# A change to a kernel

A Trainium2 kernel in Tile for eight cores. Each change is traced through the code before it is run; then its result is given, and at the end why.

## The inputs

From the reference program:

~~~python
D_MODEL = 1024
BATCH = 1
SEQ = 512
DEPTH = 1
CHUNK = 64
PLE_DIM = 256
HEAD_DIM = 64
SWA_HEADS = 8
SWA_KV_HEADS = 2
SWA_GROUP = SWA_HEADS // SWA_KV_HEADS
WINDOW = 128
SWA_BLOCK = WINDOW
FOX_HEADS = 8
FOX_BLOCK = 128
D_FF = 4 * D_MODEL
N_BRANCH = 2
RMS_EPS = 1e-6
SWA_Q = SWA_HEADS * HEAD_DIM
SWA_KV = SWA_KV_HEADS * HEAD_DIM
FOX_W = FOX_HEADS * HEAD_DIM
GATE_W = N_BRANCH * D_MODEL
SPLIT_POINTS = tuple(np.cumsum([SWA_Q, SWA_KV, SWA_KV, FOX_W, FOX_W, FOX_W, FOX_HEADS]).tolist())
D_IN = SPLIT_POINTS[-1] + GATE_W
kernel_name = "hybrid_swa_sink_fox_gated_block"
_drawn_inputs = setup_float32
def setup_float32(seed: int = 0) -> dict:
    key = jax.random.key(0)
    ks = jax.random.split(key, 18)
    def dense(k, fan_in, fan_out):
        return jax.random.normal(k, (DEPTH, fan_in, fan_out), jnp.float32) * fan_in ** -0.5
    def gain(k, shape):
        return 1.0 + 0.02 * jax.random.normal(k, shape, jnp.float32)
    return {
        "x": jax.random.normal(ks[0], (BATCH, SEQ, D_MODEL), jnp.float32),
        "p": jax.random.normal(ks[1], (DEPTH, BATCH, SEQ, PLE_DIM), jnp.float32),
        "g_mix": gain(ks[2], (DEPTH, D_MODEL)),
        "w_in": dense(ks[3], D_MODEL, D_IN),
        "b_forget": 3.0 + 0.5 * jax.random.normal(ks[4], (DEPTH, FOX_HEADS), jnp.float32),
        "swa_sinks": 0.5 * jax.random.normal(ks[5], (DEPTH, SWA_HEADS), jnp.float32),
        "w_br_swa": dense(ks[6], SWA_Q, D_MODEL),
        "w_br_fox": dense(ks[7], FOX_W, D_MODEL),
        "w_mix_out": dense(ks[8], D_MODEL, D_MODEL),
        "g_mlp": gain(ks[9], (DEPTH, D_MODEL)),
        "w_ff1": dense(ks[10], D_MODEL, D_FF),
        "w_ff2": dense(ks[11], D_FF, D_MODEL),
        "g_ple": gain(ks[12], (DEPTH, D_MODEL)),
        "w_ple_gate": dense(ks[13], D_MODEL, D_MODEL),
        "w_ple_proj": dense(ks[14], PLE_DIM, D_MODEL),
        "g_final": gain(ks[15], (D_MODEL,)),
    }
def setup_float32(seed=0):
    import zlib
    import numpy as np
    out = dict(_drawn_inputs(seed))
    spreads = {}
    factors = {'g_mix': 7.913,
     'swa_sinks': 8.0,
     'g_mlp': 9.432,
     'g_ple': 200.0,
     'g_final': 23.847,
     'p': 8.0,
     'w_ple_gate': 8.0,
     'w_ple_proj': 8.0}
    for name, (base, spread) in spreads.items():
        noise = np.random.default_rng([zlib.crc32(name.encode()), seed]).standard_normal(out[name].shape)
        drawn = base * np.exp(spread * noise) if base else spread * noise
        out[name] = __import__('jax').numpy.asarray(drawn.astype(out[name].dtype))
    for name, factor in factors.items():
        out[name] = (out[name] * factor).astype(out[name].dtype)
    return out
def setup_inputs():
    return {k: jnp.asarray(v).astype(jnp.bfloat16) for k, v in setup_float32(0).items()}
~~~

## The kernel

This version passes the check below.

~~~python
import concourse.bass as bass
from concourse import mybir
from concourse.libnrt import PhysicalAddress, get_dma_mask_from_physical, logical_to_physical_core_id
from concourse.masks import make_identity
BF = mybir.dt.bfloat16
F16 = mybir.dt.float16
F32 = mybir.dt.float32
AF = mybir.ActivationFunctionType
ALU = mybir.AluOpType
AX = mybir.AxisListType
ET = mybir.EngineType
ALL8 = ("core_a", "core_b", "hbm")
GROUPS = [list(range(8))]
EPS = 1e-6
NEG = -1e30
LNEXP = "natural_log_exp_and_others"
SIGM = "sigmoid_and_others"
def input_shard_spec():
    return {
        "p": (None, None, ALL8, None),
        "x": (None, ALL8, None),
        "b_forget": (None, ALL8),
        "swa_sinks": (None, ALL8),
        "w_ff1": (None, None, ALL8),
        "w_ff2": (None, ALL8, None),
    }
def kernel(tc, ins, outs):
    nc = tc.nc
    with (
        tc.sbuf_pool(name="sb", bufs=1) as sb,
        tc.sbuf_pool(name="wk", bufs=3) as wk,
        tc.psum_pool(name="ps", bufs=1) as pp,
        tc.manual_schedule(engines={ET.PE, ET.Activation, ET.DVE, ET.SP}),
    ):
        body(tc, nc, ins, outs[0], sb, wk, pp)
def body(tc, nc, ins, out, sb, wk, pp):
    V, S, G, T, D = nc.vector, nc.scalar, nc.gpsimd, nc.tensor, nc.sync
    def psA(name, dt=F32, shape=(128, 512)):
        return pp.tile(list(shape), dt, name=name, tag="A", bufs=4)
    def psB(name, dt=F32, shape=(128, 512)):
        return pp.tile(list(shape), dt, name=name, tag="B", bufs=2)
    def psC(name, dt=F32, shape=(128, 512)):
        return pp.tile(list(shape), dt, name=name, tag="C", bufs=2)
    def after(later, earlier):
        tc.add_manual_dep(later.ins, earlier.ins.name,
                          mybir.DependencyInfo(mybir.DependencyClass.Sync, mybir.DependencyReason.DATA),
                          reason="order of loads")
        return later
    S.preload_act_table_set(LNEXP)
    xo = sb.tile([64, 1024], BF, name="xo")
    S.dma_start(out=xo[:], in_=ins["x"][0])
    w_in = ins["w_in"][0].rearrange("(k p) n -> p k n", p=128)
    wf8 = sb.tile([128, 8, 8], BF, name="wf8")
    S.dma_start(out=wf8[:], in_=w_in[:, :, 2304:2312])
    graw = sb.tile([8, 4, 128], BF, name="graw")
    gnames = ("g_mix", "g_mlp", "g_ple", "g_final")
    def load_g(i):
        src = ins[gnames[i]][:] if i == 3 else ins[gnames[i]][0]
        return (S if i == 0 else D).dma_start(out=graw[:, i, :], in_=src.rearrange("(k p) -> k p", p=128))
    load_g(0)
    bfo = sb.tile([128, 1], BF, name="bfo")
    S.dma_start(out=bfo[:], in_=ins["b_forget"][:, :].to_broadcast([128, 1]))
    wbr = sb.tile([128, 8, 1024], BF, name="wbr", tag="big16")
    def load_br(h):
        D.dma_start(out=wbr[0:64, h:h + 2, :], in_=ins["w_br_swa"][0, h * 64:(h + 2) * 64].rearrange("(h d) n -> d h n", d=64))
        D.dma_start(out=wbr[64:128, h:h + 2, :], in_=ins["w_br_fox"][0, h * 64:(h + 2) * 64].rearrange("(h d) n -> d h n", d=64))
    pid = D.partition_id()
    QA, QB, KA, KB = (sb.tile([128, 512], F16, name=nm) for nm in ("QA", "QB", "KA", "KB"))
    sph = sb.tile([128, 4, 128], F16, name="sph")
    vz = sb.tile([128, 4, 3, 64], F16, name="vz")
    sinkc = sb.tile([128, 1], BF, name="sinkc")
    wq = sb.tile([128, 8, 128], BF, name="wq")
    wkk = sb.tile([128, 8, 128], BF, name="wkk")
    wv = sb.tile([128, 8, 128], BF, name="wv")
    wf = sb.tile([128, 8, 1], BF, name="wf")
    wg = sb.tile([128, 8, 256], BF, name="wg")
    kv = (pid // 4) * 64
    D.dma_start(out=wq[:, :, 0:64], in_=w_in[:, :, bass.ds(pid * 64, 64)])
    D.dma_start(out=wq[:, :, 64:128], in_=w_in[:, :, bass.ds(pid * 64 + 768, 64)])
    D.dma_start(out=wkk[:, :, 0:64], in_=w_in[:, :, bass.ds(kv + 512, 64)])
    D.dma_start(out=wkk[:, :, 64:128], in_=w_in[:, :, bass.ds(pid * 64 + 1280, 64)])
    zero = sb.tile([128, 512], BF, name="zero")
    V.memset(zero[:], 0.0)
    slopes = sb.tile([128, 8], F32, name="slopes")
    for h in range(8):
        V.memset(slopes[:, h:h + 1], 2.0 ** (-(h + 1)))
    islopes = sb.tile([128, 8], F32, name="islopes")
    for h in range(8):
        V.memset(islopes[:, h:h + 1], 2.0 ** (h + 1))
    pid_s = S.partition_id()
    myslope = sb.tile([128, 1], F32, name="myslope")
    S.copy(myslope[:], slopes[:, bass.ds(pid_s, 1)])
    myislope = sb.tile([128, 1], F32, name="myislope")
    S.copy(myislope[:], islopes[:, bass.ds(pid_s, 1)])
    onesb = sb.tile([128, 128], BF, name="onesb")
    V.memset(onesb[:], 1.0)
    eps = sb.tile([128, 1], F32, name="eps")
    V.memset(eps[:], EPS)
    ramp = sb.tile([128, 32], BF, name="ramp")
    V.tensor_tensor_scan(ramp[:], onesb[:, 0:32], zero[:, 0:32], 0.0, op0=ALU.add, op1=ALU.add)
    rampT = sb.tile([128, 32], BF, name="rampT")
    V.transpose(rampT[:], ramp[:])
    idb = sb.tile([128, 128], BF, name="idb")
    V.memset(idb[:], 0.0)
    for i in range(4):
        r = slice(32 * i, 32 * i + 32)
        V.tensor_tensor(idb[r, r], ramp[r, :], rampT[r, :], op=ALU.is_equal)
    def warm(n, w=512, ps=None):
        t = (ps or psB)("warm")
        for _ in range(n):
            T.matmul(t[:, 0:w], zero[:, 0:128], zero[:, 0:w], start=True, stop=True)
    warm(40, 64)
    xops = [psA("xops", BF, (128, 4, 64)) for _ in range(2)]
    for k in range(8):
        T.transpose(xops[k // 4][:, k % 4, :], xo[:, k * 128:(k + 1) * 128], idb[0:64, 0:64])
    gps = psC("gps", BF, (128, 4, 8))
    gT = sb.tile([128, 32], F32, name="gT")
    T.transpose(gps[:, 0, :], graw[:, 0, :], idb[0:8, 0:8])
    V.tensor_copy(gT[:, 0:8], gps[:, 0, :])
    def gB(i, k0, k1, w=64):
        return gT[:, 8 * i + k0:8 * i + k1].unsqueeze(2).to_broadcast([128, k1 - k0, w])
    def rstd_tail(sp, nm):
        ln = sb.tile([128, 64], F32, name="ln" + nm)
        S.activation(ln[:], sp[:], AF.Ln, bias=eps[:], scale=1.0 / 1024)
        r = sb.tile([128, 64], F32, name="r" + nm)
        S.activation(r[:], ln[:], AF.Exp, scale=-0.5)
        return r
    def stat_mm(sp, sq, k0, k1):
        for k in range(k0, k1):
            T.matmul(sp[:], onesb[:], sq[:, k, :], start=k == 0, stop=k == 7)
    H = ((0, 4), (4, 8))
    UA = ((0, 1), (1, 2), (2, 4), (4, 6), (6, 8))
    PIECES = ((0, 1), (1, 3), (3, 8))
    def norm_mul(nm, hg, r, pieces):
        u = []
        for i, (a, b) in enumerate(pieces):
            t = sb.tile([128, b - a, 64], F16, name=f"{nm}{i}")
            last = V.tensor_tensor(t[:], hg[:, a:b, :], r[:].unsqueeze(1).to_broadcast([128, b - a, 64]), op=ALU.mult)
            u.append(t)
        return u, last
    def gather_u(u, nm, tag, pieces):
        res = []
        for i, (a, b) in enumerate(pieces):
            t = sb.tile([128, b - a, 8, 64], F16, name=f"{nm}{i}", tag=f"{tag}{i}")
            with tc.collective(replica_groups=GROUPS, shared_outs=[t[:]], sems=1, stream=f"{nm}{i}") as cc:
                (recv,) = cc.sems
                inc = cc.remote_dma_broadcast_einops(t[:], u[i][:], remote_sem=recv, repeat="R p k f -> S p k R f")
                cc.wait_inc(recv, inc, acquire=[t[:]])
            res += [t[:, k] for k in range(b - a)]
        return res
    sq1 = sb.tile([128, 8, 64], BF, name="sq1")
    xg = sb.tile([128, 8, 64], F32, name="xg")
    ssp1 = psC("ssp1", F32, (128, 64))
    for i, (a, b) in enumerate(H):
        S.activation(sq1[:, a:b], xops[i][:], AF.Square)
        V.tensor_tensor(xg[:, a:b], xops[i][:], gB(0, a, b), op=ALU.mult)
        warm(1 if i else 3, 128)
        stat_mm(ssp1, sq1, a, b)
    r1 = rstd_tail(ssp1, "1")
    S.copy(wf[:], wf8[:, :, bass.ds(pid_s, 1)])
    xT = sb.tile([128, 8, 64], BF, name="xT")
    for i, (a, b) in enumerate(H):
        S.copy(xT[:, a:b], xops[i][:])
    u1, last_u1 = norm_mul("u1", xg, r1, UA)
    warm(20, 128)
    ua = gather_u(u1, "ua", "ua", UA)
    def load_w(t, ap, k0, k1, dep=None):
        r = ap.rearrange("(k p) n -> p k n", p=128)
        i = D.dma_start(out=t[:, k0:k1, :], in_=r[:, k0:k1, :])
        if dep is not None:
            after(i, dep)
    after(D.dma_start(out=wv[:, :, 0:64], in_=w_in[:, :, bass.ds(kv + 640, 64)]), last_u1)
    D.dma_start(out=wv[:, :, 64:128], in_=w_in[:, :, bass.ds(pid * 64 + 1792, 64)])
    D.dma_start(out=sinkc[:], in_=ins["swa_sinks"][:, :].to_broadcast([128, 1]))
    for i in range(2):
        D.dma_start(out=wg[:, i * 4:i * 4 + 4, :], in_=w_in[:, i * 4:i * 4 + 4, bass.ds(pid * 256 + 2312, 256)])
    for i in range(1, 4):
        load_g(i)
    po = sb.tile([64, 256], BF, name="po")
    D.dma_start(out=po[:], in_=ins["p"][0, 0])
    for h in range(0, 8, 2):
        load_br(h)
    wmix = sb.tile([128, 8, 1024], BF, name="wmix")
    for k in range(0, 5):
        load_w(wmix, ins["w_mix_out"][0], k, k + 1)
    tri = sb.tile([128, 512], F16, name="tri")
    G.memset(tri[:], 1.0)
    G.affine_select(out=tri[:], in_=tri[:], compare_op=ALU.is_ge, fill=0.0, base=0,
                    pattern=[[1, 512]], channel_multiplier=-1)
    cmask = sb.tile([128, 128], BF, name="cmask")
    G.memset(cmask[:], 0.0)
    G.affine_select(out=cmask[:], in_=cmask[:], compare_op=ALU.is_ge, fill=NEG, base=0,
                    pattern=[[-1, 128]], channel_multiplier=1)
    dist = sb.tile([128, 256], F32, name="dist")
    G.iota(dist[:], [[-1, 256]], base=128, channel_multiplier=1, allow_small_or_imprecise_dtypes=True)
    idh = sb.tile([128, 128], F16, name="idh")
    V.tensor_copy(idh[:], idb[:])
    idq = sb.tile([128, 128], F16, name="idq")
    V.tensor_scalar(idq[:], idb[:], 1.0 / 256, None, op0=ALU.mult)
    dmask = sb.tile([128, 257], BF, name="dmask")
    V.scalar_tensor_tensor(dmask[:, 0:256], dist[:], -1.0, dist[:], op0=ALU.mult, op1=ALU.min)
    V.memset(dmask[0:64, 192:256], NEG)
    V.memset(dmask[64:128, 0:64], NEG)
    dslope = sb.tile([128, 128], BF, name="dslope")
    V.tensor_scalar(dslope[:], idb[:], myslope[:], None, op0=ALU.mult)
    losel = sb.tile([64, 1], F32, name="losel")
    V.memset(losel[:], 0.0)
    V.memset(losel[0:2, :], -1.0)
    V.memset(losel[0:1, :], 0.0)
    V.memset(sph[:], 0.0)
    G.memset(QB[0:64, :], 0.0)
    G.memset(QB[0:3, :], 1.0)
    G.memset(QA[64:128, :], 0.0)
    G.memset(KA[64:128, :], 0.0)
    G.memset(vz[:, :, 1, :], 0.0)
    LAND = ((1, 2), (2, 3), (3, 5), (5, 7), (7, 8))
    land = [sb.tile([64, b - a, 1024], BF, name=f"land{a}") for a, b in LAND]
    for t in land:
        G.memset(t[:], 0.0)
    qp = psA("qp")
    kp = psA("kp")
    def qk_mm(w, p, k0, k1):
        for k in range(k0, k1):
            T.matmul(p[:], w[:, k, :], ua[k], start=k == 0, stop=k == 7)
    def f_mm():
        for t in range(4):
            for k in range(8):
                T.matmul(fps[:, t:t + 1], ua[k][:, 2 * t:2 * t + 2, :], wf[:, k, :], start=k == 0, stop=k == 7)
    vps = {}
    def v_mm(i):
        p = psB("vps", F32, (128, 2, 128))
        for t in range(2):
            for k in range(8):
                T.matmul(p[:, t, :], ua[k][:, 4 * i + 2 * t:4 * i + 2 * t + 2, :], wv[:, k, :], start=k == 0, stop=k == 7)
        vps[i] = p
    def evac_half(eng, t, p, r, sc=1.0):
        r = slice(64 * r, 64 * r + 64)
        if eng is S:
            S.activation(t[r, :], p[r, :], AF.Copy, scale=sc)
        else:
            V.tensor_scalar(t[r, :], p[r, :], sc, None, op0=ALU.mult)
    fps = psC("fps", F32, (128, 4))
    lf, na, sp = (sb.tile([128, 4], F32, name=nm) for nm in ("lf", "na", "sp"))
    def sp_in():
        V.tensor_scalar(lf[:], fps[:], bfo[:], None, op0=ALU.add)
        V.scalar_tensor_tensor(na[:], lf[:], -1.0, lf[:], op0=ALU.mult, op1=ALU.min)
    def sp_act():
        S.activation(na[:], na[:], AF.Exp)
        S.activation(na[:], na[:], AF.Ln, bias=1.0)
    def sp_hi():
        V.scalar_tensor_tensor(sp[:], lf[:], 0.0, na[:], op0=ALU.min, op1=ALU.subtract)
        V.tensor_scalar(sph[:, :, 0:2], sp[:].unsqueeze(2).to_broadcast([128, 4, 2]), -1.0, None, op0=ALU.mult)
        V.scalar_tensor_tensor(sph[:, :, 2], sp[:], -1.0, sph[:, :, 0], op0=ALU.mult, op1=ALU.subtract)
    def v_out(eng, i):
        (S.copy if eng is S else V.tensor_copy)(vz[:, 2 * i:2 * i + 2, 0:3:2, :],
                                                vps[i][:].rearrange("p t (h d) -> p t h d", h=2))
    cps = psC("cps")
    chi = sb.tile([64, 512], F16, name="chi")
    def dec_mm():
        for t in range(4):
            T.matmul(cps[:, t * 128:512], sph[:, t, :], tri[:, 0:512 - t * 128], start=t == 0, stop=t == 3)
    def c_hi():
        S.copy(chi[:], cps[0:64, :])
    def c_lo():
        V.scalar_tensor_tensor(KB[0:64, :], chi[:], losel[:], cps[0:64, :], op0=ALU.mult, op1=ALU.add)
    oTs = []
    def oT_init(i):
        t = psC("oT")
        T.matmul(t[:, 256 * i:256 * i + 256], zero[:, 0:128], zero[:, 0:256], start=True, stop=False, skip_group_check=True)
        oTs.append(t)
    oS = sb.tile([128, 512], F16, name="oS")
    gsend = sb.tile([128, 2, 512], F16, name="gsend")
    class Unit:
        def __init__(self, half, n):
            self.half, self.n = half, n
            self.kb0 = (n - 1 if n else 0) if half == 0 else 0
            self.nk = n + 1 - self.kb0
            self.w = self.nk * 128
        def scores(self):
            qs = slice(self.n * 128, (self.n + 1) * 128)
            ks = slice(self.kb0 * 128, (self.n + 1) * 128)
            w = self.w
            s = self.s = psA("s")
            if self.half == 0:
                T.matmul(s[:, 0:w + 1], dslope[:], dmask[:, 256 - w:257], start=True, stop=False)
                T.matmul(s[:, 0:w], QA[:, qs], KA[:, ks], start=False, stop=True)
                self.we = w + 1
            else:
                T.matmul(s[:, 0:w], QB[:, qs], KB[:, ks], start=True, stop=False)
                T.matmul(s[:, w - 128:w], idb[:], cmask[:], start=False, stop=True)
                self.we = w
        def rmax(self):
            self.nm = wk.tile([128, 1], F32, name="nm", bufs=6)
            V.tensor_reduce(self.nm[:], self.s[:, 0:self.we], axis=AX.X, op=ALU.max, negate=True)
        def exp(self):
            self.P = wk.tile([128, 513], F16, name="P", bufs=6)
            self.rs = wk.tile([128, 1], F32, name="rs", bufs=6)
            S.activation(self.P[:, 0:self.we], self.s[:, 0:self.we], AF.Exp, bias=self.nm[:], accum_out=self.rs[:])
        def recip(self):
            self.rc = wk.tile([128, 1], F32, name="rc", bufs=8)
            V.reciprocal(self.rc[:], self.rs[:])
        def diag(self, eng):
            self.dr = wk.tile([128, 128], F16, name="dr", bufs=8)
            eng.tensor_scalar(self.dr[:], idh[:], self.rc[:], None, op0=ALU.mult)
        def trans(self):
            self.pt = psB("pt")
            for j in range(self.nk):
                T.matmul(self.pt[:, j * 128:(j + 1) * 128], self.P[:, j * 128:(j + 1) * 128], self.dr[:], start=True, stop=True)
        def evac(self, eng):
            self.PT = wk.tile([128, 512], F16, name="PT", bufs=8)
            (S.copy if eng is S else V.tensor_copy)(self.PT[:, 0:self.w], self.pt[:, 0:self.w])
        def pv(self):
            h, n = self.half, self.n
            for j in range(self.nk):
                T.matmul(oTs[n // 2][:, n * 128:(n + 1) * 128], vz[:, self.kb0 + j, h:h + 2, :],
                         self.PT[:, j * 128:(j + 1) * 128], start=False, stop=False, skip_group_check=True)
    gall = sb.tile([128, 2, 8, 64], F16, name="gall")
    def gate_act(b, gp):
        r = S.activation(gsend[:, b, :], gp[:], AF.Sigmoid)
        dst = gall[:, b]
        with tc.collective(replica_groups=GROUPS, shared_outs=[dst], sems=1, stream=f"g{b}") as cc:
            (recv,) = cc.sems
            inc = cc.remote_dma_broadcast_einops(dst, gsend[:, b, :], remote_sem=recv, rearrange="R p (S f) -> S p R f")
            cc.wait_inc(recv, inc, acquire=[dst])
        return r
    A = [Unit(0, n) for n in range(4)]
    B = [Unit(1, n) for n in range(4)]
    oT_init(0)
    gp = [None, None]
    def gate_part(b, k0, k1):
        if gp[b] is None:
            gp[b] = psA("gp")
        for k in range(k0, k1):
            T.matmul(gp[b][:], wg[:, k, b * 128:(b + 1) * 128], ua[k], start=k == 0, stop=k == 7)
    qk_mm(wkk, kp, 0, 1)
    qk_mm(wq, qp, 0, 1)
    qk_mm(wq, qp, 1, 2)
    qk_mm(wkk, kp, 1, 2)
    qk_mm(wq, qp, 2, 4)
    qk_mm(wkk, kp, 2, 4)
    qk_mm(wkk, kp, 4, 6)
    qk_mm(wq, qp, 4, 6)
    f_mm()
    qk_mm(wq, qp, 6, 8)
    sp_in()
    qk_mm(wkk, kp, 6, 8)
    sp_act()
    evac_half(V, QB, qp, 1, 0.125)
    evac_half(S, QA, qp, 0, 0.125)
    v_mm(1)
    sp_hi()
    V.tensor_scalar(dmask[:, 256:257], sinkc[:], myislope[:], None, op0=ALU.mult)
    evac_half(S, KB, kp, 1)
    evac_half(V, KA, kp, 0)
    dec_mm()
    v_out(S, 1)
    A[0].scores()
    A[3].scores()
    c_hi()
    A[0].rmax()
    A[2].scores()
    A[3].rmax()
    v_mm(0)
    A[0].exp()
    c_lo()
    A[3].exp()
    A[0].recip()
    A[2].rmax()
    B[3].scores()
    v_out(S, 0)
    A[3].recip()
    B[2].scores()
    A[0].diag(V)
    A[3].diag(G)
    A[2].exp()
    A[1].scores()
    B[3].rmax()
    A[0].trans()
    oT_init(1)
    A[0].evac(S)
    gate_part(0, 0, 2)
    A[2].recip()
    B[2].rmax()
    B[3].exp()
    A[2].diag(G)
    A[3].trans()
    A[1].rmax()
    gate_part(0, 2, 4)
    B[2].exp()
    A[3].evac(V)
    A[0].pv()
    B[0].scores()
    B[3].recip()
    A[2].trans()
    B[3].diag(V)
    A[1].exp()
    A[3].pv()
    B[2].recip()
    B[1].scores()
    B[2].diag(V)
    B[3].trans()
    A[2].evac(S)
    B[0].rmax()
    gate_part(1, 0, 2)
    B[1].rmax()
    B[0].exp()
    A[1].recip()
    B[3].evac(V)
    B[1].exp()
    gate_part(1, 2, 4)
    A[1].diag(G)
    S.preload_act_table_set(SIGM)
    B[2].trans()
    B[1].recip()
    B[1].diag(V)
    A[2].pv()
    B[0].recip()
    A[1].trans()
    B[2].evac(V)
    gate_part(1, 4, 6)
    B[0].diag(G)
    A[1].evac(V)
    B[1].trans()
    B[2].pv()
    B[1].evac(S)
    B[0].trans()
    A[1].pv()
    B[3].pv()
    B[0].evac(V)
    B[1].pv()
    B[0].pv()
    last_o = V.tensor_copy(oS[:, 256:512], oTs[1][:, 256:512])
    gate_part(1, 6, 8)
    last_o = V.tensor_copy(oS[:, 0:256], oTs[0][:, 0:256])
    oall = sb.tile([128, 8, 64], F16, name="oall")
    with tc.collective(replica_groups=GROUPS, shared_outs=[oall[:]], sems=1, stream="o") as cc:
        (recv,) = cc.sems
        inc = cc.remote_dma_broadcast_einops(oall[:], oS[:], remote_sem=recv, rearrange="R p (S f) -> S p R f")
        cc.wait_inc(recv, inc, acquire=[oall[:]])
    gate_part(0, 4, 6)
    last_g = gate_act(1, gp[1])
    gate_part(0, 6, 8)
    last_g = gate_act(0, gp[0])
    S.preload_act_table_set(LNEXP)
    for k in range(5, 8):
        load_w(wmix, ins["w_mix_out"][0], k, k + 1, {5: last_o, 6: last_g}.get(k))
    mp = []
    def mp_init(i):
        a, b = H[i]
        p = psB("mp", F32, (128, 4, 64))
        T.matmul(p[:], idb[:], xT[:, a:b, :], start=True, stop=False, skip_group_check=True)
        mp.append(p)
    gps = psC("gps2", BF, (128, 3, 8))
    for i in range(3):
        T.transpose(gps[:, i, :], graw[:, 1 + i, :], idb[0:8, 0:8])
    V.tensor_copy(gT[:, 8:32], gps[:])
    mp_init(0)
    t1 = sb.tile([128, 8, 64], F16, name="t1")
    t2 = sb.tile([128, 8, 64], F16, name="t2")
    mixed = sb.tile([128, 8, 64], F16, name="mixed")
    for a, b in H:
        ya = psA("ya", F32, (128, 4, 64))
        yb = psA("yb", F32, (128, 4, 64))
        for m in range(a, b):
            ms = slice(m * 128, (m + 1) * 128)
            for h in range(8):
                T.matmul(ya[:, m - a, :], wbr[0:64, h, ms], oall[0:64, h, :], start=h == 0, stop=h == 7)
                T.matmul(yb[:, m - a, :], wbr[64:128, h, ms], oall[64:128, h, :], start=h == 0, stop=h == 7)
        def by_core(t):
            return t.rearrange("p (r b) f -> p r b f", b=2)
        gv = gall[:].rearrange("p b r f -> p r b f")
        for e in (slice(1, 2), slice(0, 1)) if a == 0 else (slice(0, 2),):
            for t, y, c in ((t1, ya, 0), (t2, yb, 4)):
                V.tensor_tensor(by_core(t[:, a:b])[:, :, e], by_core(y[:])[:, :, e],
                                gv[:, c + a // 2:c + b // 2, e], op=ALU.mult)
        V.tensor_tensor(mixed[:, a:b], t1[:, a:b], t2[:, a:b], op=ALU.add)
    mp_init(1)
    def proj64(p, w, src, k0, k1, m0=0, m1=8):
        for m in range(m0, m1):
            for k in range(k0, k1):
                T.matmul(p[:, m - m0, :], w[:, k, m * 128:(m + 1) * 128], src[:, k, :], start=k == k0, stop=k == k1 - 1)
    w1 = sb.tile([128, 8, 512], BF, name="w1")
    for k in range(0, 8, 2):
        load_w(w1, ins["w_ff1"][0], k, k + 2, last_g if k == 0 else None)
    def mix_mm(i, k0, k1):
        a, b = H[i]
        for m in range(a, b):
            for k in range(k0, k1):
                T.matmul(mp[i][:, m - a, :], wmix[:, k, m * 128:(m + 1) * 128], mixed[:, k, :], start=False, stop=False,
                         skip_group_check=True)
    h1 = sb.tile([128, 8, 64], F16, name="h1")
    hg1 = sb.tile([128, 8, 64], F32, name="hg1")
    sq2 = sb.tile([128, 8, 64], BF, name="sq2")
    ssp2 = psC("ssp2", F32, (128, 64))
    mix_mm(0, 0, 4)
    mix_mm(1, 0, 4)
    mix_mm(0, 4, 6)
    mix_mm(1, 4, 6)
    mix_mm(0, 6, 8)
    mix_mm(1, 6, 8)
    pops = psC("pops", BF, (128, 2, 64))
    for k in range(2):
        T.transpose(pops[:, k, :], po[:, k * 128:(k + 1) * 128], idb[0:64, 0:64])
    for i, (a, b) in enumerate(H):
        S.activation(sq2[:, a:b], mp[i][:], AF.Square)
        V.tensor_tensor(hg1[:, a:b], mp[i][:], gB(1, a, b), op=ALU.mult)
        stat_mm(ssp2, sq2, a, b)
        warm(8 if i else 1, ps=psA)
    r2 = rstd_tail(ssp2, "2")
    u2, last_u2 = norm_mul("u2", hg1, r2, PIECES)
    for i, (a, b) in enumerate(H):
        S.copy(h1[:, a:b], mp[i][:])
    poT = sb.tile([128, 2, 64], BF, name="poT")
    V.tensor_copy(poT[:], pops[:])
    ub = gather_u(u2, "ub", "ub", PIECES)
    w2 = sb.tile([128, 4, 1024], BF, name="w2")
    for k in range(4):
        load_w(w2, ins["w_ff2"][0], k, k + 1, last_u2 if k == 0 else None)
    wproj = sb.tile([128, 2, 1024], BF, name="wproj")
    load_w(wproj, ins["w_ple_proj"][0], 0, 2)
    wple = sb.tile([128, 8, 1024], BF, name="wple", tag="big16")
    for k in range(8):
        load_w(wple, ins["w_ple_gate"][0], k, k + 1)
    aT = sb.tile([128, 4, 512], F16, name="aT")
    fp = [psA("fp") for _ in range(4)]
    for k0, k1 in PIECES[:-1]:
        for m in range(4):
            for k in range(k0, k1):
                T.matmul(fp[m][:], w1[:, k, m * 128:(m + 1) * 128], ub[k], start=k == 0, stop=False)
    for m in range(4):
        for k in range(PIECES[-1][0], 8):
            T.matmul(fp[m][:], w1[:, k, m * 128:(m + 1) * 128], ub[k], start=False, stop=k == 7)
        rl = wk.tile([128, 512], F16, name="rl")
        S.activation(rl[:], fp[m][:], AF.Relu, scale=1.0 / 16)
        V.tensor_tensor(aT[:, m, :], rl[:], rl[:], op=ALU.mult)
    CH = [(0, 2), (2, 4), (4, 6), (6, 7), (7, 8)]
    recvs = []
    h2 = sb.tile([128, 8, 64], F16, name="h2")
    hg2 = sb.tile([128, 8, 64], F32, name="hg2")
    sq3 = sb.tile([128, 8, 64], BF, name="sq3")
    ssp3 = psC("ssp3", F32, (128, 64))
    def ff2_mm(dp, m, k0, k1, t0=0, t1=512):
        for k in range(k0, k1):
            T.matmul(dp[:], w2[:, k, m * 128:(m + 1) * 128], aT[:, k, t0:t1], start=k == 0, stop=k == 3)
    def ff2_chunk(c):
        a, b = CH[c]
        n = b - a
        ds_ = wk.tile([128, n, 512], F16, name=f"ds{n}", bufs=3 if n == 2 else 2)
        if c == 4:
            for i, (f, t0) in enumerate(((V.tensor_copy, 0), (S.copy, 256))):
                dp = psA("dp", F32, (128, 256))
                ff2_mm(dp, a, 0, 4, t0, t0 + 256)
                f(ds_[:, 0, t0:t0 + 256], dp[:])
        elif c == 0:
            dps = [psA("dp") for _ in range(2)]
            for k0, k1 in ((0, 3), (3, 4)):
                for m in range(2):
                    ff2_mm(dps[m], m, k0, k1)
            V.tensor_copy(ds_[:, 0, :], dps[0][:])
            S.copy(ds_[:, 1, :], dps[1][:])
        else:
            for m in range(a, b):
                dp = psA("dp")
                ff2_mm(dp, m, 0, 4)
                if m % 2 or m == 6:
                    S.copy(ds_[:, m - a, :], dp[:])
                else:
                    V.tensor_copy(ds_[:, m - a, :], dp[:])
        dr_ = wk.tile([128, 8, n, 64], F16, name=f"drr{n}", bufs=3 if n == 2 else 2)
        with tc.collective(replica_groups=GROUPS, shared_outs=[dr_[:]], sems=1, stream=f"d{c}") as cc:
            (recv,) = cc.sems
            inc = cc.remote_dma_broadcast_einops(dr_[:], ds_[:], remote_sem=recv, rearrange="R p m (S f) -> S p R m f")
            cc.wait_inc(recv, inc, acquire=[dr_[:]])
        recvs.append(dr_)
    def sum_chunk_dve(c):
        a, b = CH[c]
        src = recvs[c]
        n = 8
        while n > 2:
            n //= 2
            t = wk.tile([128, n, b - a, 64], F16, name=f"tree{n}", bufs=1)
            V.tensor_tensor(t[:], src[:, 0:n], src[:, n:2 * n], op=ALU.add)
            src = t
        s1 = wk.tile([128, b - a, 64], F32, name="tree1", bufs=1)
        V.tensor_tensor(s1[:], src[:, 0], src[:, 1], op=ALU.add)
        V.scalar_tensor_tensor(h2[:, a:b, :], s1[:], 256.0, h1[:, a:b, :], op0=ALU.mult, op1=ALU.add)
        S.activation(sq3[:, a:b], h2[:, a:b], AF.Square)
    def sum_chunk(c):
        a, b = CH[c]
        sp2 = psB("sp2", F32, (128, b - a, 64))
        if c == 4:
            T.matmul(sp2[:], idq[:], h1[:, a:b, :], start=True, stop=False)
        for r in range(8):
            T.matmul(sp2[:], idh[:], recvs[c][:, r, :, :], start=r == 0 and c < 4, stop=r == 7)
        if c == 4:
            S.activation(sq3[:, a:b], sp2[:], AF.Square, scale=256.0)
            V.tensor_scalar(h2[:, a:b, :], sp2[:], 256.0, None, op0=ALU.mult)
            return
        V.scalar_tensor_tensor(h2[:, a:b, :], sp2[:], 256.0, h1[:, a:b, :], op0=ALU.mult, op1=ALU.add)
        S.activation(sq3[:, a:b], h2[:, a:b], AF.Square)
    for c in range(5):
        ff2_chunk(c)
        if c == 2:
            sum_chunk_dve(0)
    for c in range(1, 4):
        sum_chunk(c)
    V.tensor_tensor(hg2[:, 0:4], h2[:, 0:4], gB(2, 0, 4), op=ALU.mult)
    sum_chunk(4)
    V.tensor_tensor(hg2[:, 4:8], h2[:, 4:8], gB(2, 4, 8), op=ALU.mult)
    stat_mm(ssp3, sq3, 0, 7)
    warm(1)
    stat_mm(ssp3, sq3, 7, 8)
    pjp = psC("pjp", F32, (128, 8, 64))
    for m in range(8):
        for k in range(2):
            T.matmul(pjp[:, m, :], wproj[:, k, m * 128:(m + 1) * 128], poT[:, k, :], start=k == 0, stop=k == 1)
    pj = sb.tile([128, 8, 64], F16, name="pj")
    warm(2)
    r3 = rstd_tail(ssp3, "3")
    S.preload_act_table_set(SIGM)
    u3 = sb.tile([128, 8, 64], F16, name="u3")
    for a, b in ((0, 2), (2, 4), (4, 8)):
        V.tensor_tensor(u3[:, a:b], hg2[:, a:b], r3[:].unsqueeze(1).to_broadcast([128, b - a, 64]), op=ALU.mult)
    V.tensor_copy(pj[:], pjp[:])
    th3 = sb.tile([128, 8, 64], F16, name="th3")
    ad = sb.tile([128, 8, 64], F16, name="ad")
    h3 = sb.tile([128, 8, 64], F16, name="h3")
    hg3 = sb.tile([128, 8, 64], BF, name="hg3")
    sq4 = sb.tile([128, 8, 64], BF, name="sq4")
    ssp4 = psC("ssp4", F32, (64, 1))
    PARTS = ((0, 3), (3, 6), (6, 8))
    lps = []
    for a, b in PARTS:
        lp = psA("lp", F32, (128, b - a, 64))
        if a == 0:
            T.matmul(lp[:], zero[:, 0:128], zero[:, 0:(b - a) * 64], start=True, stop=False, skip_group_check=True)
            for k in range(8):
                for m in range(a, b):
                    T.matmul(lp[:, m - a, :], wple[:, k, m * 128:(m + 1) * 128], u3[:, k, :], start=False, stop=False,
                             skip_group_check=True)
        else:
            proj64(lp, wple, u3, 0, 8, a, b)
        lps.append(lp)
    KS = 5
    ops = [psB("op", BF, (64, KS * 128)), psB("op", BF, (64, (8 - KS) * 128))]
    def th(i):
        a, b = PARTS[i]
        S.activation(th3[:, a:b], lps[i][:], AF.Sigmoid)
    def ad_(i):
        a, b = PARTS[i]
        V.tensor_tensor(ad[:, a:b], th3[:, a:b], pj[:, a:b], op=ALU.mult)
    def h3_(i):
        a, b = PARTS[i]
        V.tensor_tensor(h3[:, a:b], ad[:, a:b], h2[:, a:b], op=ALU.add)
    def hg_(eng, i):
        a, b = PARTS[i]
        eng.tensor_tensor(hg3[:, a:b], h3[:, a:b], gB(3, a, b), op=ALU.mult)
    def sq_(eng, i):
        a, b = PARTS[i]
        if eng is S:
            S.activation(sq4[:, a:b], h3[:, a:b], AF.Square)
        else:
            eng.tensor_tensor(sq4[:, a:b], h3[:, a:b], h3[:, a:b], op=ALU.mult)
    th(0)
    ad_(0)
    h3_(0)
    th(1)
    hg_(G, 0)
    sq_(S, 0)
    ad_(1)
    th(2)
    h3_(1)
    S.preload_act_table_set(LNEXP)
    hg_(G, 1)
    ad_(2)
    sq_(V, 1)
    h3_(2)
    sq_(V, 2)
    hg_(V, 2)
    def op_(k):
        t, o = ops[k // KS], k % KS * 128
        T.transpose(t[:, o:o + 128], hg3[:, k, :], idb[:])
    for a, b in ((0, 3), (3, 8)):
        for k in range(a, b):
            T.matmul(ssp4[:], sq4[:, k, :], onesb[:, 0:1], start=k == 0, stop=k == 7)
        if a == 0:
            warm(1)
        for k in range(a, b):
            op_(k)
    r4 = sb.tile([64, 1], F32, name="r4")
    ln4 = sb.tile([64, 1], F32, name="ln4")
    S.activation(ln4[:], ssp4[:], AF.Ln, bias=eps[0:64], scale=1.0 / 1024)
    S.activation(r4[:], ln4[:], AF.Exp, scale=-0.5)
    ob = sb.tile([64, 1024], BF, name="ob")
    S.activation(ob[:, KS * 128:], ops[1][:], AF.Copy, scale=r4[:])
    V.tensor_scalar(ob[:, 0:KS * 128], ops[0][:], r4[:], None, op0=ALU.mult)
    D.dma_start(out=out[0, 0:64], in_=ob[:])
    with tc.collective(replica_groups=GROUPS, shared_outs=[t[:] for t in land], sems=5, stream="z") as cc:
        for arm in tc.SwitchCoreId([ET.Pool], n=256):
            rank = arm.logical % 8
            def phys(r):
                return logical_to_physical_core_id(arm.logical - rank + r, arm.node_id_4)
            to = PhysicalAddress.from_phys(phys(0), node_id=arm.node_id_4)
            for i, (a, b) in enumerate(LAND):
                if a <= rank < b:
                    cc.remote_dma(land[i][:, rank - a, :], ob[:], remote_sem=cc.sems[i], pid=to.pnc, routing_id=to.rid,
                                  dma_engine_mask=get_dma_mask_from_physical(arm.pa.phys, to.phys))
            if rank == 0:
                cc.wait_entry_barrier(synchronizes=[t[:] for t in land])
                for i, (a, b) in enumerate(LAND):
                    n = sum(get_dma_mask_from_physical(phys(r), to.phys).bit_count() for r in range(a, b))
                    cc.wait_inc(cc.sems[i], n, acquire=[land[i][:]])
    for i, (a, b) in enumerate(LAND):
        (D if i % 2 else S).dma_start(out=out[0, a * 64:b * 64].rearrange("(r p) f -> p r f", p=64), in_=land[i][:])
~~~

## The check

Each version is built for the chip and then run in the instruction-level simulator with its race detector on. The run must end, and the outputs must be finite and agree with the reference within bounds. A version can fail by a data race, a semaphore race, a deadlock, NaN or inf, wrong values, a read of memory that it has not written, or a refusal by the build. The simulator fills memory that was never written with NaN and refuses most reads of bytes that still belong to an earlier tile. Tile gives a tile its slot at its first write; tiles of one tag take their slots in the order in which the code first writes them, while other ready work may be reordered; a deadlock over slots is found when the kernel is built.

## Change 1, to the kernel above

~~~diff
--- before.py
+++ after.py
@@ -56,10 +56,10 @@
     gnames = ("g_mix", "g_mlp", "g_ple", "g_final")
     def load_g(i):
         src = ins[gnames[i]][:] if i == 3 else ins[gnames[i]][0]
-        return (S if i == 0 else D).dma_start(out=graw[:, i, :], in_=src.rearrange("(k p) -> k p", p=128))
+        return (S if i < 2 else D).dma_start(out=graw[:, i, :], in_=src.rearrange("(k p) -> k p", p=128))
     load_g(0)
+    load_g(1)
     bfo = sb.tile([128, 1], BF, name="bfo")
-    S.dma_start(out=bfo[:], in_=ins["b_forget"][:, :].to_broadcast([128, 1]))
     wbr = sb.tile([128, 8, 1024], BF, name="wbr", tag="big16")
     def load_br(h):
         D.dma_start(out=wbr[0:64, h:h + 2, :], in_=ins["w_br_swa"][0, h * 64:(h + 2) * 64].rearrange("(h d) n -> d h n", d=64))
@@ -89,9 +89,6 @@
         V.memset(islopes[:, h:h + 1], 2.0 ** (h + 1))
     pid_s = S.partition_id()
     myslope = sb.tile([128, 1], F32, name="myslope")
-    S.copy(myslope[:], slopes[:, bass.ds(pid_s, 1)])
-    myislope = sb.tile([128, 1], F32, name="myislope")
-    S.copy(myislope[:], islopes[:, bass.ds(pid_s, 1)])
     onesb = sb.tile([128, 128], BF, name="onesb")
     V.memset(onesb[:], 1.0)
     eps = sb.tile([128, 1], F32, name="eps")
@@ -115,8 +112,9 @@
         T.transpose(xops[k // 4][:, k % 4, :], xo[:, k * 128:(k + 1) * 128], idb[0:64, 0:64])
     gps = psC("gps", BF, (128, 4, 8))
     gT = sb.tile([128, 32], F32, name="gT")
-    T.transpose(gps[:, 0, :], graw[:, 0, :], idb[0:8, 0:8])
-    V.tensor_copy(gT[:, 0:8], gps[:, 0, :])
+    for i in range(2):
+        T.transpose(gps[:, i, :], graw[:, i, :], idb[0:8, 0:8])
+    V.tensor_copy(gT[:, 0:16], gps[:, 0:2, :])
     def gB(i, k0, k1, w=64):
         return gT[:, 8 * i + k0:8 * i + k1].unsqueeze(2).to_broadcast([128, k1 - k0, w])
     def rstd_tail(sp, nm):
@@ -157,6 +155,9 @@
         warm(1 if i else 3, 128)
         stat_mm(ssp1, sq1, a, b)
     r1 = rstd_tail(ssp1, "1")
+    S.copy(myslope[:], slopes[:, bass.ds(pid_s, 1)])
+    myislope = sb.tile([128, 1], F32, name="myislope")
+    S.copy(myislope[:], islopes[:, bass.ds(pid_s, 1)])
     S.copy(wf[:], wf8[:, :, bass.ds(pid_s, 1)])
     xT = sb.tile([128, 8, 64], BF, name="xT")
     for i, (a, b) in enumerate(H):
@@ -169,12 +170,13 @@
         i = D.dma_start(out=t[:, k0:k1, :], in_=r[:, k0:k1, :])
         if dep is not None:
             after(i, dep)
-    after(D.dma_start(out=wv[:, :, 0:64], in_=w_in[:, :, bass.ds(kv + 640, 64)]), last_u1)
+    after(D.dma_start(out=bfo[:], in_=ins["b_forget"][:, :].to_broadcast([128, 1])), last_u1)
+    (D.dma_start(out=wv[:, :, 0:64], in_=w_in[:, :, bass.ds(kv + 640, 64)]))
     D.dma_start(out=wv[:, :, 64:128], in_=w_in[:, :, bass.ds(pid * 64 + 1792, 64)])
     D.dma_start(out=sinkc[:], in_=ins["swa_sinks"][:, :].to_broadcast([128, 1]))
     for i in range(2):
         D.dma_start(out=wg[:, i * 4:i * 4 + 4, :], in_=w_in[:, i * 4:i * 4 + 4, bass.ds(pid * 256 + 2312, 256)])
-    for i in range(1, 4):
+    for i in range(2, 4):
         load_g(i)
     po = sb.tile([64, 256], BF, name="po")
     D.dma_start(out=po[:], in_=ins["p"][0, 0])
@@ -450,10 +452,6 @@
         p = psB("mp", F32, (128, 4, 64))
         T.matmul(p[:], idb[:], xT[:, a:b, :], start=True, stop=False, skip_group_check=True)
         mp.append(p)
-    gps = psC("gps2", BF, (128, 3, 8))
-    for i in range(3):
-        T.transpose(gps[:, i, :], graw[:, 1 + i, :], idb[0:8, 0:8])
-    V.tensor_copy(gT[:, 8:32], gps[:])
     mp_init(0)
     t1 = sb.tile([128, 8, 64], F16, name="t1")
     t2 = sb.tile([128, 8, 64], F16, name="t2")
@@ -498,9 +496,11 @@
     mix_mm(1, 4, 6)
     mix_mm(0, 6, 8)
     mix_mm(1, 6, 8)
-    pops = psC("pops", BF, (128, 2, 64))
+    pops = psC("pops", BF, (128, 2, 72))
+    for i in range(2):
+        T.transpose(pops[:, i, 64:72], graw[:, 2 + i, :], idb[0:8, 0:8])
     for k in range(2):
-        T.transpose(pops[:, k, :], po[:, k * 128:(k + 1) * 128], idb[0:64, 0:64])
+        T.transpose(pops[:, k, 0:64], po[:, k * 128:(k + 1) * 128], idb[0:64, 0:64])
     for i, (a, b) in enumerate(H):
         S.activation(sq2[:, a:b], mp[i][:], AF.Square)
         V.tensor_tensor(hg1[:, a:b], mp[i][:], gB(1, a, b), op=ALU.mult)
@@ -510,8 +510,9 @@
     u2, last_u2 = norm_mul("u2", hg1, r2, PIECES)
     for i, (a, b) in enumerate(H):
         S.copy(h1[:, a:b], mp[i][:])
+    V.tensor_copy(gT[:, 16:32].rearrange("p (i k) -> p i k", i=2), pops[:, :, 64:72])
     poT = sb.tile([128, 2, 64], BF, name="poT")
-    V.tensor_copy(poT[:], pops[:])
+    V.tensor_copy(poT[:], pops[:, :, 0:64])
     ub = gather_u(u2, "ub", "ub", PIECES)
     w2 = sb.tile([128, 4, 1024], BF, name="w2")
     for k in range(4):
~~~

### Trace

1. Hunks in the diff's order.
 - `load_g`: the queue choice becomes `S if i < 2`. `load_g(1)` is added after `load_g(0)`, and the `bfo` load leaves the S queue. Buffers: `graw[:, 1, :]`, `bfo`.
 - The two `S.copy` calls into `myslope` and `myislope` leave their early place; `myislope` is now declared later.
 - `gps`: two transposes instead of one, and the copy fills `gT[:, 0:16]`. PSUM tag C.
 - The two slope copies reappear after `r1 = rstd_tail(ssp1, "1")`.
 - On D, `bfo` is loaded with the dependency on `last_u1`; the first `wv` load loses its own. The `load_g` loop starts at 2.
 - `gps2` (tag C), its three transposes and the copy into `gT[:, 8:32]` are gone.
 - `pops` grows to (128, 2, 72); two gain transposes go to columns 64:72 and the `po` transposes to 0:64.
 - After the `h1` copies, V copies `pops[:, :, 64:72]` to `gT[:, 16:32]`, then `pops[:, :, 0:64]` to `poT`.

2. Is every row of `graw` still loaded exactly once before its transpose? i=0 and i=1 are issued on S at the start; i=2 and i=3 on D by `for i in range(2, 4)`. `gnames[1]` is `g_mlp`, so `src = ins["g_mlp"][0]`, 1024 values viewed as [8, 128]. The readers are `graw[:, i, :]` for i in 0..1, then `graw[:, 2 + i, :]` for i in 0..1, which are rows 2 and 3. Each transpose follows its load in the text, so Tile records read-after-write edges and generates the semaphores. Two DMAs on one queue need no order here, since they fill disjoint columns.

3. Does the early gain copy fit its operands? `gps` is (128, 4, 8) bf16. The trips write byte offsets 0..15 and 16..31. Only `gps[:, 0:2, :]` is read, so the unwritten half stays untouched. The output `gT[:, 0:16]` is [128, 16] and the input [128, 2, 8]: 16 elements per partition, dense on both sides. The removed copy into `gT[:, 8:32]` from a [128, 3, 8] tile shows that the builder takes a flat output of equal count. The Trainium skill's PSUM page says that a 2-byte PE transpose lands correctly when runs are even and start on 4-byte boundaries; 8 elements at offsets 0 and 16 do.

4. Does `gT` hold the right gain at each use? `gB(0)` reads columns 0:8 and `gB(1)` reads 8:16, both filled by the early copy. `gB(2)` and `gB(3)` read 16:24 and 24:32. The later copy writes `gT[:, 16:32].rearrange("p (i k) -> p i k", i=2)`: i=0 takes row 2 (`g_ple`) into 16:24, i=1 takes row 3 (`g_final`) into 24:32. Its text place is after `norm_mul("u2", ...)`, and the first `gB(2, 0, 4)` comes after all of ff2. On V that is program order, with Tile's dependency besides. `hg_(G, 0)` reads 24:27 on another engine, and Tile orders it by the recorded write. No column is read before it is written.

5. Is the new `pops` layout legal? A row i is 72 bf16, 144 bytes; the tile is 288 bytes, inside one 2 KiB bank. The gain outputs start at bytes 128 and 272 with 16-byte runs; the `po` outputs start at 0 and 144 with 128-byte runs. All are multiples of 4 and even in count, so pairs fill aligned words. The gain transpose gives [128, 8] from `graw` [8, 128] with `idb[0:8, 0:8]`, the `po` one [128, 64] from [64, 128] with `idb[0:64, 0:64]`. Each transpose clears bits of the bank but not data, and nothing accumulates in it, so the four outputs survive. V reads of bf16 PSUM need only element alignment.

6. Do the slots of tag C still rotate without a cycle? First writes: `gps`, `ssp1`, `oT` 0 (by `oT_init(0)`), `fps`, `cps`, `oT` 1 (by `oT_init(1)`), then formerly `gps2`. With two slots: `gps` and `ssp1` are read out before `oT` 0 and `fps`; `cps` follows `fps`, whose reader is `sp_in()`; `oT` 1 follows `cps`, read last by `c_lo()`. None of that changes. Now `pops` takes a slot freed by one of the two `last_o` copies, which stand far earlier on V, and `ssp2` takes the other. In the text the `pops` transposes precede `stat_mm(ssp2, ...)`, which matches the PE order.
 Next is `ssp3`, then `pjp`. `pops` is released by the `poT` copy, which V reaches after `u2`; `u2` needs `r2`, which needs `ssp2`, already held. Nothing in that chain waits for `ssp3`. Then `ssp4` takes `ssp3`'s slot after `rstd_tail(ssp3, "3")`. With one tile fewer in the chain, no wait comes back on itself.

7. Could V's two reads of `pops` meet a write in the bank? All four transposes precede both reads, with edges on the tile. A later PE write into that slot belongs to the next tile and depends on the release, hence on both copies. S reading `mp` meanwhile is in tag B's banks, and live tiles never share a bank.

8. Do the moved slope copies reach their readers? `myslope` is read by `dslope` on V, written in the text after `gather_u`; the copies stand right after `r1`. S order is Ln, Exp, `myslope`, `myislope`, `wf`, `xT`. V before `dslope` needs `r1` and `xops`, never something that S does after waiting on `dslope`. `myislope` is read only at `dmask[:, 256:257]`, later still. `pid_s` was already used at the same place by the `wf` copy. The `slopes` memsets on V come first. A copy costs no table switch: copy is in every set.

9. What does the moved `bfo` load wait for, and can D block? It waits for `last_u1` on V, which needs `xo`, `graw` rows 0 and 1 (all S loads), and PE and S work; none depends on a D load issued after `bfo`. D is manually scheduled, so `wv` follows that wait in issue order. The removed edge on `wv` ordered loads only; `wv` is otherwise unwritten, and `v_mm` waits on its completion. `bfo` itself is read in `sp_in()` through a tracked edge, after the write in the text. The [128, 1] broadcast source matches `sinkc`'s form and involves no cast, so the SP queue may issue it.

10. Does PE now stall in a circle at the start? The second `gps` transpose waits for `graw[:, 1, :]`, a DMA on S with no prior wait other than earlier S issues. It finishes regardless of PE. Likewise `pops` waits for rows 2 and 3 and `po` on D; those loads wait for `last_u1` at most, long past.

11. Remaining names: `gps2` has no other reader, and `gps` is not used later. SBUF growth is nil. No semaphore of a collective is touched.

12. Weighing: no fault was found. The riskiest new access is V's strided read of `pops[:, :, 64:72]` into `gT[:, 16:32]`, closed by the two transposes with `graw[:, 2 + i, :]` standing ahead of it and by the first `gB(2, ...)` standing well after it. The forecast is that the version passes.

Verdict before the run: it passes the check (chance of passing: 92 in 100).

### Result

The version passed the check.

## Why change 1 passed

A near version deadlocked:

~~~text
concourse.bass_interp.DeadlockException: Deadlock detected!
Tile ssp2_852 (needed by I-925, InstMatmult from kernel.py::128) is waiting for a slot of tag 'C' of pool 'ps' (bufs=2); all of that tag's slots are held by gps2_917, pops_920.
If the tiles on a line above must be live at the same time, raise bufs= for their tag or give some of them another tag.
Core 0, ins I-926, InstMatmult from kernel.py::128 deadlocked waiting for instruction I-925, InstMatmult from kernel.py::128 to start in instruction I-926
Core 0, ins I-927, InstMatmult from kernel.py::128 deadlocked waiting for instruction I-926, InstMatmult from kernel.py::128 to start in instruction I-927
[cut]
~~~

From that version to this one:

~~~diff
--- before.py
+++ after.py
@@ -497,10 +497,9 @@
     mix_mm(0, 6, 8)
     mix_mm(1, 6, 8)
-    gps = psC("gps2", BF, (128, 2, 8))
+    pops = psC("pops", BF, (128, 2, 72))
     for i in range(2):
-        T.transpose(gps[:, i, :], graw[:, 2 + i, :], idb[0:8, 0:8])
-    pops = psC("pops", BF, (128, 2, 64))
+        T.transpose(pops[:, i, 64:72], graw[:, 2 + i, :], idb[0:8, 0:8])
     for k in range(2):
-        T.transpose(pops[:, k, :], po[:, k * 128:(k + 1) * 128], idb[0:64, 0:64])
+        T.transpose(pops[:, k, 0:64], po[:, k * 128:(k + 1) * 128], idb[0:64, 0:64])
     for i, (a, b) in enumerate(H):
         S.activation(sq2[:, a:b], mp[i][:], AF.Square)
@@ -512,7 +511,7 @@
     for i, (a, b) in enumerate(H):
         S.copy(h1[:, a:b], mp[i][:])
-    V.tensor_copy(gT[:, 16:32], gps[:])
+    V.tensor_copy(gT[:, 16:32].rearrange("p (i k) -> p i k", i=2), pops[:, :, 64:72])
     poT = sb.tile([128, 2, 64], BF, name="poT")
-    V.tensor_copy(poT[:], pops[:])
+    V.tensor_copy(poT[:], pops[:, :, 0:64])
     ub = gather_u(u2, "ub", "ub", PIECES)
     w2 = sb.tile([128, 4, 1024], BF, name="w2")
~~~

The place most likely to break is tag C of the PSUM pool, two slots, around the second norm. `pops` and `ssp2` must be live together: `poT` and the `gT[:, 16:32]` copy read `pops` only after `norm_mul("u2", ...)`, which needs `r2`, hence the finished `ssp2`. That fills both slots, so no third tile of the tag may be first written before `ssp2` and read after `u2`.

The line that keeps it right is `pops = psC("pops", BF, (128, 2, 72))`: the two gain transposes go to columns 64:72 of the tile that needs a slot anyway for the `po` transposes.

The near version put them in their own `gps = psC("gps2", BF, (128, 2, 8))`, read by `V.tensor_copy(gT[:, 16:32], gps[:])` after `u2`. Its message names this: `ssp2_852` waits for tag 'C' while `gps2_917` and `pops_920` hold both slots. Their releases come from V copies placed behind `u2`, which needs `ssp2`; the circle closes. V is manually scheduled, so the copies cannot move ahead.

The count, two slots for tag C, comes from `bufs=2` in `psC` and from the message; a tile's release depends on all its accessors, so its slot is held until the last reader. The four transposes write disjoint columns of one bank and accumulate nothing, so sharing costs no correctness.

The trace in hindsight. Step 6 decides it: it places `pops` and `ssp2` in the two slots and sees that `pops` is released only after `u2`, whose `ssp2` is "already held". It does not say that a third live tile there would deadlock, though "one tile fewer in the chain" points at the count.

Step 6 lists the tag's first writes with `fps` after "`oT` 0 (by `oT_init(0)`)", and the order agrees with the code; "`gps` and `ssp1` are read out before `oT` 0 and `fps`" is sound too. The byte counts of step 5 (144 per row, 288 in all, offsets 128 and 272) recount correctly. The pass settles the doubts of steps 6, 8 and 9 about circular waits, in the build and the simulator only; on a chip, not run.

To carry over. When a transpose or its copy-out moves past a statistic that shares its PSUM tag, count the tiles of that tag that are first written before the statistic and whose last reader waits on it, plus the statistic itself, against `bufs`.
